# Rescheduling the VectorE softplus and per-head parameter chain around the activation split loop, and dropping one semaphore

A Trainium2 kernel in raw Bass, reviewed for correctness before it was run.

## The reference

~~~python
import jax, jax.numpy as jnp
from jax import lax
import numpy as np
D_MODEL = 2048
BATCH = 1
SEQ = 512
DEPTH = 1
PLE_DIM = 256
ATTN_HEADS = 8
HEAD_DIM = 128
ATTN_WIDTH = ATTN_HEADS * HEAD_DIM
MOBA_BLOCK = 256
MOBA_TOPK = 3
QUERY_CHUNK = 16
LRU_WIDTH = 1024
LRU_BLOCKS = 8
LRU_BLOCK_DIM = LRU_WIDTH // LRU_BLOCKS
CONV_WIDTH = 4
LRU_C = 8.0
EPS = 1e-6
NEG = -1e30
IN_SPLITS = (ATTN_WIDTH, ATTN_WIDTH, ATTN_WIDTH, ATTN_WIDTH, LRU_WIDTH, LRU_WIDTH, D_MODEL, D_MODEL)
D_IN = sum(IN_SPLITS)
kernel_name = "moba_rglru_gated_hybrid"
def rms_norm(x, g):
    xf = x.astype(jnp.float32)
    y = xf * lax.rsqrt(jnp.mean(xf * xf, axis=-1, keepdims=True) + EPS)
    return (y * g.astype(jnp.float32)).astype(x.dtype)
def moba_attention(q, k, v):
    B, S, H, Dh = q.shape
    nblk = -(-S // MOBA_BLOCK)
    S_pad = nblk * MOBA_BLOCK
    pad = ((0, 0), (0, S_pad - S), (0, 0), (0, 0))
    q, k, v = [jnp.pad(t, pad).transpose(0, 2, 1, 3) for t in (q, k, v)]
    kb = k.reshape(B, H, nblk, MOBA_BLOCK, Dh)
    vb = v.reshape(B, H, nblk, MOBA_BLOCK, Dh)
    k_mean = jnp.mean(kb.astype(jnp.float32), axis=3)
    gate = jnp.einsum('bhsd,bhnd->bhsn', q.astype(jnp.float32), k_mean)
    qblk = jnp.arange(S_pad) // MOBA_BLOCK
    past = jnp.arange(nblk)[None, :] < qblk[:, None]
    gate = jnp.where(past, gate, NEG)
    n_sel = min(MOBA_TOPK, max(nblk - 1, 1))
    _, sel = lax.top_k(gate, n_sel)
    sel_valid = sel < qblk[:, None]
    n_chunk = S_pad // QUERY_CHUNK
    def to_chunks(t):
        return jnp.moveaxis(t.reshape(B, H, n_chunk, QUERY_CHUNK, *t.shape[3:]), 2, 0)
    starts = jnp.arange(n_chunk, dtype=jnp.int32) * QUERY_CHUNK
    scale = Dh ** -0.5
    gather = jax.vmap(jax.vmap(lambda blocks, idx: blocks[idx]))
    def chunk_fn(args):
        qc, sc, vc, start = args
        cblk = start // MOBA_BLOCK
        k_own = lax.dynamic_index_in_dim(kb, cblk, axis=2, keepdims=False)
        v_own = lax.dynamic_index_in_dim(vb, cblk, axis=2, keepdims=False)
        k_sel = gather(kb, sc)
        v_sel = gather(vb, sc)
        s_own = jnp.einsum('bhqd,bhld->bhql', qc, k_own, preferred_element_type=jnp.float32) * scale
        qpos = start + jnp.arange(QUERY_CHUNK)
        kpos = cblk * MOBA_BLOCK + jnp.arange(MOBA_BLOCK)
        s_own = jnp.where(kpos[None, :] <= qpos[:, None], s_own, NEG)
        s_sel = jnp.einsum('bhqd,bhqkld->bhqkl', qc, k_sel, preferred_element_type=jnp.float32) * scale
        s_sel = jnp.where(vc[..., None], s_sel, NEG)
        s = jnp.concatenate([s_own, s_sel.reshape(B, H, QUERY_CHUNK, n_sel * MOBA_BLOCK)], axis=-1)
        pr = jax.nn.softmax(s, axis=-1).astype(v.dtype)
        p_own = pr[..., :MOBA_BLOCK]
        p_sel = pr[..., MOBA_BLOCK:].reshape(B, H, QUERY_CHUNK, n_sel, MOBA_BLOCK)
        return (jnp.einsum('bhql,bhld->bhqd', p_own, v_own)
                + jnp.einsum('bhqkl,bhqkld->bhqd', p_sel, v_sel))
    out = lax.map(chunk_fn, (to_chunks(q), to_chunks(sel), to_chunks(sel_valid), starts))
    out = jnp.moveaxis(out, 0, 2).reshape(B, H, S_pad, Dh)[:, :, :S]
    return out.transpose(0, 2, 1, 3)
def causal_depthwise_conv(x, w, b):
    y = lax.conv_general_dilated(x, w[:, None, :], window_strides=(1,),
                                 padding=[(CONV_WIDTH - 1, 0)],
                                 dimension_numbers=('NWC', 'WIO', 'NWC'),
                                 feature_group_count=x.shape[-1])
    return y + b
def rg_lru(x, w_r, b_r, w_i, b_i, lam):
    B, S, W = x.shape
    xb = x.reshape(B, S, LRU_BLOCKS, LRU_BLOCK_DIM)
    r = jax.nn.sigmoid(jnp.einsum('bsnd,nde->bsne', xb, w_r).reshape(B, S, W) + b_r)
    i = jax.nn.sigmoid(jnp.einsum('bsnd,nde->bsne', xb, w_i).reshape(B, S, W) + b_i)
    log_a = -LRU_C * r.astype(jnp.float32) * jax.nn.softplus(-lam.astype(jnp.float32))
    a = jnp.exp(log_a)
    mult = jnp.sqrt(-jnp.expm1(2.0 * log_a))
    u = mult * (i * x).astype(jnp.float32)
    def combine(left, right):
        a1, b1 = left
        a2, b2 = right
        return a1 * a2, a2 * b1 + b2
    _, h = lax.associative_scan(combine, (a, u), axis=1)
    return h.astype(x.dtype)
def setup_inputs(seed: int = 0) -> dict:
    key = jax.random.key(seed)
    ks = jax.random.split(key, 20)
    n = jax.random.normal
    f32 = jnp.float32
    u = jax.random.uniform(ks[11], (DEPTH, LRU_WIDTH), f32, 0.9, 0.999)
    s = u ** (1.0 / LRU_C)
    lru_lambda = jnp.log(s) - jnp.log1p(-s)
    return {
        "x": n(ks[0], (BATCH, SEQ, D_MODEL), f32),
        "p": n(ks[1], (DEPTH, BATCH, SEQ, PLE_DIM), f32),
        "norm_g": 1.0 + 0.02 * n(ks[2], (DEPTH, D_MODEL), f32),
        "w_in": n(ks[3], (DEPTH, D_MODEL, D_IN), f32) * D_MODEL ** -0.5,
        "q_norm_g": 1.0 + 0.02 * n(ks[4], (DEPTH, HEAD_DIM), f32),
        "k_norm_g": 1.0 + 0.02 * n(ks[5], (DEPTH, HEAD_DIM), f32),
        "conv_w": n(ks[6], (DEPTH, CONV_WIDTH, LRU_WIDTH), f32) * CONV_WIDTH ** -0.5,
        "conv_b": 0.01 * n(ks[7], (DEPTH, LRU_WIDTH), f32),
        "lru_wr": n(ks[8], (DEPTH, LRU_BLOCKS, LRU_BLOCK_DIM, LRU_BLOCK_DIM), f32) * LRU_BLOCK_DIM ** -0.5,
        "lru_br": 0.01 * n(ks[9], (DEPTH, LRU_WIDTH), f32),
        "lru_wi": n(ks[10], (DEPTH, LRU_BLOCKS, LRU_BLOCK_DIM, LRU_BLOCK_DIM), f32) * LRU_BLOCK_DIM ** -0.5,
        "lru_bi": 0.01 * n(ks[12], (DEPTH, LRU_WIDTH), f32),
        "lru_lambda": lru_lambda,
        "w_up_attn": n(ks[13], (DEPTH, ATTN_WIDTH, D_MODEL), f32) * ATTN_WIDTH ** -0.5,
        "w_up_lru": n(ks[14], (DEPTH, LRU_WIDTH, D_MODEL), f32) * LRU_WIDTH ** -0.5,
        "w_out": n(ks[15], (DEPTH, D_MODEL, D_MODEL), f32) * D_MODEL ** -0.5,
        "ple_norm_g": 1.0 + 0.02 * n(ks[16], (DEPTH, D_MODEL), f32),
        "w_ple_gate": n(ks[17], (DEPTH, D_MODEL, D_MODEL), f32) * D_MODEL ** -0.5,
        "b_ple_gate": 0.01 * n(ks[18], (DEPTH, D_MODEL), f32),
        "w_ple": n(ks[19], (DEPTH, PLE_DIM, D_MODEL), f32) * PLE_DIM ** -0.5,
    }
def reference(x, p, norm_g, w_in, q_norm_g, k_norm_g, conv_w, conv_b, lru_wr, lru_br,
              lru_wi, lru_bi, lru_lambda, w_up_attn, w_up_lru, w_out, ple_norm_g,
              w_ple_gate, b_ple_gate, w_ple):
    B, S, _ = x.shape
    split_points = [int(v) for v in np.cumsum(IN_SPLITS)[:-1]]
    for l in range(DEPTH):
        h = rms_norm(x, norm_g[l])
        proj = jnp.einsum('bsd,de->bse', h, w_in[l])
        q, k, v, g_attn, xr, g_lru, m_attn, m_lru = jnp.split(proj, split_points, axis=-1)
        q = rms_norm(q.reshape(B, S, ATTN_HEADS, HEAD_DIM), q_norm_g[l])
        k = rms_norm(k.reshape(B, S, ATTN_HEADS, HEAD_DIM), k_norm_g[l])
        v = v.reshape(B, S, ATTN_HEADS, HEAD_DIM)
        ya = moba_attention(q, k, v).reshape(B, S, ATTN_WIDTH) * jax.nn.silu(g_attn)
        xr = causal_depthwise_conv(xr, conv_w[l], conv_b[l])
        yb = rg_lru(xr, lru_wr[l], lru_br[l], lru_wi[l], lru_bi[l], lru_lambda[l]) * jax.nn.silu(g_lru)
        ua = jnp.einsum('bse,ed->bsd', ya, w_up_attn[l])
        ub = jnp.einsum('bse,ed->bsd', yb, w_up_lru[l])
        merged = jax.nn.sigmoid(m_attn) * ua + jax.nn.sigmoid(m_lru) * ub
        x = x + jnp.einsum('bsd,de->bse', merged, w_out[l])
        pg = jax.nn.sigmoid(jnp.einsum('bsd,de->bse', rms_norm(x, ple_norm_g[l]), w_ple_gate[l]) + b_ple_gate[l])
        x = x + jnp.einsum('bsk,kd->bsd', p[l], w_ple[l]) * pg
    return x
_drawn_inputs = setup_inputs
def setup_inputs(seed=0):
    import zlib
    import numpy as np
    out = dict(_drawn_inputs(seed))
    spreads = {}
    factors = {'norm_g': 8.0,
     'q_norm_g': 8.0,
     'k_norm_g': 8.0,
     'conv_b': 14.285,
     'lru_br': 64.0,
     'lru_bi': 64.0,
     'ple_norm_g': 64.0,
     'b_ple_gate': 64.0,
     'p': 3.145,
     'w_ple_gate': 4.711,
     'w_ple': 3.149}
    for name, (base, spread) in spreads.items():
        noise = np.random.default_rng([zlib.crc32(name.encode()), seed]).standard_normal(out[name].shape)
        drawn = base * np.exp(spread * noise) if base else spread * noise
        out[name] = __import__('jax').numpy.asarray(drawn.astype(out[name].dtype))
    for name, factor in factors.items():
        out[name] = (out[name] * factor).astype(out[name].dtype)
    return out
~~~

## The kernel before

This version passed the check below.

Parts that the change does not touch are left out, as marked.

~~~python
from contextlib import ExitStack
import concourse.bass as bass
from concourse import mybir
F32 = mybir.dt.float32
F32R = mybir.dt.float32r
BF16 = mybir.dt.bfloat16
ALU = mybir.AluOpType
ACT = mybir.ActivationFunctionType
AX_X = mybir.AxisListType.X
P = 128
SEQ = 512
TT = SEQ // P
DM = 2048
KC = DM // P
HEADS = 8
WIDTH = HEADS * P
PLE = 256
PC = PLE // P
CONV = 4
LRU_C = 8.0
EPS = 1e-6
NEG = -1e30
TINY = 2.0 ** -116
SCALE = float(P) ** -0.5
SLAB = 1024
STAGES = 4
SPLITS = 2
HALF = SLAB // P
PAIR = SLAB // SEQ
COLG = DM // SEQ
OFF_Q, OFF_K, OFF_V, OFF_GA, OFF_XR, OFF_GL = (i * WIDTH for i in range(6))
OFF_MA = 6 * WIDTH
OFF_ML = OFF_MA + DM
PARTS = (OFF_K, OFF_Q, OFF_V, OFF_XR, OFF_GA, OFF_GL)
A_SLABS = 2 * len(PARTS)
B_SLABS = 6
C_SLABS = KC // PAIR
B0 = HEADS * A_SLABS
C0 = B0 + KC * B_SLABS
P0 = C0 + COLG * C_SLABS
D0 = P0 + COLG
MERGED_PAIRS = (range(0, 2), range(2, 4), range(4, KC // 2))
END = D0 + COLG * C_SLABS
HROWS = 8
R_NORM = HEADS * HROWS
R_PLE = R_NORM + KC
R_QG = R_PLE + KC
R_KG = R_QG + 1
ROWS = R_KG + 1
H_CB, H_BR, H_BI, H_LAM, H_PC, H_NC = 4, 5, 6, 7, 8, 9
HCOLS = 10
ATANH = [1.0 / n for n in range(17, 1, -2)]
def layer(nc, x, p, norm_g, w_in, q_norm_g, k_norm_g, conv_w, conv_b, lru_wr, lru_br, lru_wi, lru_bi,
          lru_lambda, w_up_attn, w_up_lru, w_out, ple_norm_g, w_ple_gate, b_ple_gate, w_ple, out):
    ctx = ExitStack()
    with ctx:
        def sb(name, shape, dt=F32, stack=ctx):
            return stack.enter_context(nc.sbuf_tensor(name, shape, dt))
        def sem(name):
            return ctx.enter_context(nc.semaphore(name))
# ... lines 61 to 68 left out
        rows = sb("rows", [P, P])
        cols = sb("cols", [P, ROWS])
        head_par = sb("head_par", [P, HEADS, HCOLS])
        hp = sb("hp", [P, HCOLS])
        w_gates = sb("w_gates", [P, 2, P])
# ... lines 74 to 77 left out
        xc_lo = sb("xc_lo", [P, SEQ], F32R)
        sp = sb("sp", [P, 6, HEADS])
        eps = sb("eps", [P, 1])
        tiny = sb("tiny", [P, 1])
# ... lines 82 to 101 left out
        q_hi, q_lo, k_hi, k_lo = pT_hi[:, 0, :], pT_lo[:, 0, :], pT_hi[:, 1, :], pT_lo[:, 1, :]
        y_hi = sb("y_hi", [P, 2 * HEADS, SEQ], F32R)
        y_lo = sb("y_lo", [P, 2 * HEADS, SEQ], F32R)
        x1T_hi, x1T_lo = y_hi, y_lo
        WIDE = TT * DM
# ... lines 107 to 143 left out
        bank = [ctx.enter_context(nc.psum_tensor(f"bank{i}", [P, SEQ], F32)) for i in range(8)]
        x_banks = bank[2:6]
        main = bank[0:2]
        score = bank[2:4]
        turn = bank[4:6]
        pv_r, kb_i = bank[6], bank[7]
        loaded = [sem(f"loaded{i}") for i in range(STAGES)]
        slab_asked = sem("slab_asked")
        hi_ready = sem("hi_ready")
        slab_split = sem("slab_split")
        slab_used = sem("slab_used")
        const_ready = sem("const_ready")
        zero_ready = sem("zero_ready")
        par_loaded = sem("par_loaded")
        par_turned = sem("par_turned")
        cols_ready = sem("cols_ready")
        prep = sem("prep")
        consts_b = sem("consts_b")
        lam_exp = sem("lam_exp")
        head_par_ready = sem("head_par_ready")
        x_loaded = [sem(f"x_loaded{t}") for t in range(TT)]
        root_table = sem("root_table")
        x_sq = sem("x_sq")
        x_root = sem("x_root")
        x_inv = sem("x_inv")
        x_scaled = sem("x_scaled")
        x_turned = sem("x_turned")
        act_hi_ready = sem("act_hi_ready")
        act_lo_ready = sem("act_lo_ready")
        evac = [sem("evac0"), sem("evac1")]
        k_squared = sem("k_squared")
        k_root = sem("k_root")
        k_inv = sem("k_inv")
        k_spread = sem("k_spread")
        k_normed = sem("k_normed")
        k_hi_ready = sem("k_hi_ready")
        k_lo_ready = sem("k_lo_ready")
        q_hi_ready = sem("q_hi_ready")
        q_split = sem("q_split")
        k_sq_step = sem("k_sq_step")
        q_squared = sem("q_squared")
        q_summed = sem("q_summed")
        q_root = sem("q_root")
        q_inv = sem("q_inv")
        q_scale_ready = sem("q_scale_ready")
        v_turned = sem("v_turned")
        v_hi_ready = sem("v_hi_ready")
        v_ready = sem("v_ready")
        scores_ready = sem("scores_ready")
        max_ready = sem("max_ready")
        bias_ready = sem("bias_ready")
        exp_ready = sem("exp_ready")
        rsum_ready = sem("rsum_ready")
        probs_ready = sem("probs_ready")
        probs_turned = sem("probs_turned")
        probsT_hi_ready = sem("probsT_hi_ready")
        probsT_ready = sem("probsT_ready")
        pv_ready = sem("pv_ready")
        ya_ready = sem("ya_ready")
        ya_hi = sem("ya_hi")
        pad_ready = sem("pad_ready")
        hp_ready = sem("hp_ready")
        gates_loaded = sem("gates_loaded")
        conv_step = sem("conv_step")
        wg_hi_ready = sem("wg_hi_ready")
        wg_split = sem("wg_split")
        xc_hi_ready = sem("xc_hi_ready")
        xc_split = sem("xc_split")
        gates_turned = sem("gates_turned")
        r_ready = sem("r_ready")
        i_ready = sem("i_ready")
        a_ready = sem("a_ready")
        th_ready = sem("th_ready")
        a2_ready = sem("a2_ready")
        m2_ready = sem("m2_ready")
        ix_ready = sem("ix_ready")
        m_ready = sem("m_ready")
        u_ready = sem("u_ready")
        h_ready = sem("h_ready")
        ga_sig = sem("ga_sig")
        gl_sig = sem("gl_sig")
        gl_ready = sem("gl_ready")
        yb_ready = sem("yb_ready")
        yb_hi = sem("yb_hi")
        y_ready = sem("y_ready")
        ma_ready = sem("ma_ready")
        ml_ready = sem("ml_ready")
        ta_ready = sem("ta_ready")
        tl_ready = sem("tl_ready")
        merged_ready = sem("merged_ready")
        mg_hi = sem("mg_hi")
        mg_lo = sem("mg_lo")
        x_back = sem("x_back")
        p_loaded = sem("p_loaded")
        p_turned = sem("p_turned")
        p_hi = sem("p_hi")
        p_lo = sem("p_lo")
        x1_tile = sem("x1_tile")
        x1_added = sem("x1_added")
        x1_squared = sem("x1_squared")
        x1_kept = sem("x1_kept")
        x1_turned = sem("x1_turned")
        gain_ready = sem("gain_ready")
        x1T_hi_ready = sem("x1T_hi_ready")
        x1T_lo_ready = sem("x1T_lo_ready")
        x1_summed = sem("x1_summed")
        x1_root = sem("x1_root")
        x1_inv = sem("x1_inv")
        b_loaded = sem("b_loaded")
        ple_kept_even = sem("ple_kept_even")
        ple_kept_odd = sem("ple_kept_odd")
        z_tile = sem("z_tile")
        z_ready = sem("z_ready")
        sig_ready = sem("sig_ready")
        gated_ready = sem("gated_ready")
        out_ready = sem("out_ready")
        end_gated = sem("end_gated")
        end_ready = sem("end_ready")
        stored = sem("stored")
        block = ctx.enter_context(nc.Block())
        def slab_view(t, slot, chunks):
            return t[:, slot, :].rearrange("p (c n) -> p c n", c=chunks)
        def loads_of(g):
            return 16 * (g // STAGES + 1)
        @block.sync
        def _(sp_eng):
            def load(slot, free_at, src, chunks):
                sp_eng.wait_ge(slab_split, free_at)
                sp_eng.sem_inc(slab_asked, 1)
                sp_eng.dma_start(slab_view(stage, slot, chunks), src).then_inc(loaded[slot], 16)
            def k_rows(w, r0, n):
                return w[r0 * P:(r0 + n) * P, :].rearrange("(c p) n -> p c n", p=P)
            def load_x(t):
                sp_eng.dma_start(wide[:, t, :], x[0, t * P:(t + 1) * P, :]).then_inc(x_loaded[t], 16)
            load_x(0)
            for r, v in ((R_PLE, ple_norm_g), (R_NORM, norm_g)):
                sp_eng.dma_start(rows[r:r + KC, :], v[0].rearrange("(h d) -> h d", d=P)).then_inc(par_loaded, 16)
            load_x(1)
            sp_eng.dma_start(rows[R_QG:R_QG + 1, :], q_norm_g).then_inc(par_loaded, 16)
            sp_eng.dma_start(rows[R_KG:R_KG + 1, :], k_norm_g).then_inc(par_loaded, 16)
            load_x(2)
            load_x(3)
            with sp_eng.Fori(0, HEADS) as h:
                for s in range(A_SLABS):
                    src = k_rows(w_in[0], (s % 2) * HALF, HALF)[:, :, PARTS[s // 2]:][:, :, bass.ds(h * P, P)]
                    load(s % STAGES, h * A_SLABS + (s + 1), src, HALF)
                    if s == 2:
                        sp_eng.wait_ge(wg_split, h + 1)
                        sp_eng.dma_start(w_gates[:, 0, :], lru_wr[0, bass.ds(h, 1), :, :].rearrange("a d e -> d (a e)"))\
                            .then_inc(gates_loaded, 16)
                        sp_eng.dma_start(w_gates[:, 1, :], lru_wi[0, bass.ds(h, 1), :, :].rearrange("a d e -> d (a e)"))\
                            .then_inc(gates_loaded, 16)
            def pair(j):
                for u in range(2):
                    parts = [(w_in[0], 0, OFF_MA), (w_in[0], HALF, OFF_MA), (w_in[0], 0, OFF_ML),
                             (w_in[0], HALF, OFF_ML), (w_up_attn[0], 0, 0), (w_up_lru[0], 0, 0)]
                    for s, (w, r0, col) in enumerate(parts):
                        n = u * B_SLABS + s
                        load(n % STAGES, j * (2 * B_SLABS) + (B0 + n + 1),
                             k_rows(w, r0, HALF)[:, :, col + u * P:][:, :, bass.ds(j * (2 * P), P)], HALF)
            with sp_eng.Fori(0, KC // 2 - 1) as j:
                pair(j)
            sp_eng.wait_ge(y_ready, 2 * HEADS)
            sp_eng.dma_start(p_raw, p[0, 0].rearrange("(t p) n -> p t n", p=P)).then_inc(p_loaded, 16)
            pair(KC // 2 - 1)
# ... lines 309 to 335 left out
        def _(pool):
# ... lines 337 to 351 left out
            pool.memset(xr_pad[:, 0:4], 0.0).then_inc(pad_ready, 1)
            with pool.Fori(0, HEADS) as h:
                pool.wait_ge(q_summed, h + 1)
                pool.wait_ge(evac[0], h * 3 + 2)
# ... lines 356 to 364 left out
                pool.tensor_tensor(wg_lo[:, :, :], w_gates[:, :, :], wg_hi[:, :, :].bitcast(F32), ALU.subtract)\
                    .then_inc(wg_split, 1)
                pool.wait_ge(head_par_ready, 1)
                pool.tensor_copy(hp[:, :], head_par[:, bass.ds(h, 1), :].rearrange("p a c -> p (a c)"))\
                    .then_inc(hp_ready, 1)
                pool.wait_ge(evac[1], h * 3 + 2)
                pool.wait_ge(k_spread, h + 1)
                pool.tensor_tensor(sqT, qT, qT, ALU.mult).then_inc(q_squared, 1)
                q_gain = cols[:, R_QG:R_QG + 1].broadcast_to([P, SEQ])
                pool.tensor_tensor(sq_raw, qT, q_gain, ALU.mult)
                pool.tensor_tensor(q_hi, qT, q_gain, ALU.mult).then_inc(q_hi_ready, 1)
# ... lines 376 to 383 left out
            with pool.Fori(0, KC) as f:
                pool.wait_ge(tl_ready, f + 3)
                pool.tensor_tensor(merged[:, bass.ds(f, 1), :].rearrange("p a n -> p (a n)"), term_a, term_l, ALU.add)\
                    .then_inc(merged_ready, 1)
            with pool.Fori(0, COLG) as c:
                pool.wait_ge(x1_added, c * TT + TT)
                pool.tensor_copy(wide[:, :, bass.ds(c * SEQ, SEQ)], x1_new).then_inc(x1_kept, 1)
            def gate_tile(c, t):
# ... lines 392 to 395 left out
                pool.tensor_tensor(wide[:, t, bass.ds(c * SEQ, SEQ)], gated[:, t, :],
                                   wide[:, t, bass.ds(c * SEQ, SEQ)], ALU.add).then_inc(out_ready, 1)
            with pool.Fori(0, COLG - 1) as c:
                for t in range(TT):
# ... lines 400 to 403 left out
        def _(pe):
# ... lines 405 to 408 left out
            def column_slab(dst, slot, x_hi, x_lo, k0, first, last):
# ... lines 410 to 412 left out
                mm.then_inc(slab_used, 1)
            def row_slab(dsts, slot, x_hi, x_lo, k0, first, last, free=None, done=None):
                for t in range(TT):
                    tok = slice(t * P, (t + 1) * P)
                    if free is not None:
                        free(t)
                    for c in range(PAIR):
                        mm = product(dsts[t][:, :], x_hi[:, k0 + c, tok], x_lo[:, k0 + c, tok],
                                     slab_view(w_hi, slot, PAIR)[:, c, :], slab_view(w_lo, slot, PAIR)[:, c, :],
                                     first and c == 0, last and c == PAIR - 1)
                    if done is not None and t < TT - 1:
                        mm.then_inc(done, 1)
                mm.then_inc(slab_used, 1)
# ... lines 426 to 514 left out
            head(0, 2)
            with pe.Fori(1, HEADS) as h:
                head(h, 0)
            pe.wait_ge(ya_ready, HEADS)
            with pe.Fori(0, KC // 2) as j:
                for u in range(2):
                    for s in range(B_SLABS):
# ... lines 522 to 524 left out
                        if s in (2, 4, 5):
                            pe.wait_ge(evac[1], HEADS * 3 + 1)
                        if s >= 4:
                            pe.wait_ge(y_ready, 2 * HEADS)
                        pe.wait_ge(slab_split, j * (2 * B_SLABS) + (B0 + n + 1 + STAGES))
                        if s < 4:
                            column_slab(bank[4 * u + s // 2][:, :], n % SPLITS, act_hi, act_lo, (s % 2) * HALF,
                                        s % 2 == 0, s % 2 == 1)
                        else:
                            column_slab(bank[4 * u + s - 2][:, :], n % SPLITS, y_hi, y_lo, (s - 4) * HEADS, True, True)
            def turn_x1(c, banks):
                for i in range(TT):
# ... lines 537 to 545 left out
            def out_group(c, first):
                for s in range(C_SLABS):
# ... lines 548 to 550 left out
                    row_slab(bank[0:4], s % SPLITS, act_hi, act_lo, s * PAIR, s == 0, s == C_SLABS - 1,
                             free=(lambda t: pe.wait_ge(x1_added, c * TT + (t + 1 - TT))) if s == 0 and not first else None,
                             done=x1_tile if s == C_SLABS - 1 else None)
                    if s == 1 and first:
                        pe.wait_ge(ml_ready, KC)
# ... lines 556 to 565 left out
            for c in range(COLG):
# ... lines 567 to 571 left out
                pe.wait_ge(slab_split, P0 + c + 1 + STAGES)
                row_slab(banks, c % SPLITS, pT_hi, pT_lo, 0, True, True, free=ple_left(c - (c + 1) // 2) if c % 2 else None)
                if c == 0:
                    pe.wait_ge(x1_added, TT * COLG)
                    turn_x1(COLG, bank[0:4])
            with pe.Fori(0, COLG) as c:
                for s in range(C_SLABS):
                    pe.wait_ge(slab_split, c * C_SLABS + (D0 + s + 1 + STAGES))
                    row_slab(bank[0:4], s % SPLITS, x1T_hi, x1T_lo, s * PAIR, s == 0, s == C_SLABS - 1,
                             free=(lambda t: pe.wait_ge(z_ready, c * TT + (t + 1))) if s == 0 else None,
                             done=z_tile if s == C_SLABS - 1 else None)
        @block.scalar
        def _(act):
            def split_hi(slot, split, staged, free_at):
                act.wait_ge(loaded[slot], staged)
                if free_at is not None:
                    act.wait_ge(slab_used, free_at)
                act.copy(w_hi[:, split, :], stage[:, slot, :]).then_inc(hi_ready, 1)
            act.dma_start(rows[0:CONV * HEADS, :], conv_w[0].rearrange("k (h d) -> (k h) d", d=P)).then_inc(par_loaded, 16)
            for k, v in ((H_CB, conv_b), (H_BR, lru_br), (H_BI, lru_bi), (H_LAM, lru_lambda)):
                act.dma_start(rows[k * HEADS:(k + 1) * HEADS, :], v[0].rearrange("(h d) -> h d", d=P))\
                    .then_inc(par_loaded, 16)
            act.wait_ge(const_ready, 1)
            act.activation(x_std[:, 0:1], eps[:, :], ACT.Sqrt).then_inc(root_table, 1)
            act.wait_ge(root_table, 1)
            for t in range(TT):
# ... lines 598 to 602 left out
                act.activation(x_std[:, t:t + 1], x_ss[:, t:t + 1], ACT.Sqrt, scale=1.0 / DM, bias=eps[:, :])\
                    .then_inc(x_root, 1)
            split_hi(0, 0, loads_of(0), None)
            act.wait_ge(cols_ready, 1)
            for c in range(KC):
                act.wait_ge(x_turned, c + 1)
                act.activation(act_hi[:, c, :], x_banks[c % 4][:, :], ACT.Identity,
                               scale=cols[:, R_NORM + c:R_NORM + c + 1]).then_inc(act_hi_ready, 1)
                if c == 3:
                    split_hi(1, 1, loads_of(1), None)
                if c == 4:
                    act.activation(sp[:, 2, :], sp[:, 1, :], ACT.Exp, scale=-1.0).then_inc(lam_exp, 1)
            with act.Fori(0, HEADS) as h:
                for s in range(A_SLABS):
                    g = s + 2
# ... lines 618 to 644 left out
                    if s == 9:
# ... lines 646 to 656 left out
                        act.wait_ge(r_ready, h + 1)
                        act.activation(a_s, r_s, ACT.Exp, scale=hp[:, H_NC:H_NC + 1]).then_inc(a_ready, 1)
                        act.activation(m_s, r_s, ACT.Tanh, scale=hp[:, H_PC:H_PC + 1]).then_inc(th_ready, 1)
                    if s == 10:
                        act.wait_ge(m2_ready, h + 1)
# ... lines 662 to 664 left out
                    if s == 11:
                        act.wait_ge(slab_used, h * A_SLABS + 12)
                        act.activation(gl_s, main[1][:, :], ACT.Sigmoid).then_inc(gl_sig, 1)
                        act.wait_ge(yb_ready, h + 1)
                        act.copy(y_hi[:, bass.ds(h + HEADS, 1), :].rearrange("p a n -> p (a n)"), y_new).then_inc(yb_hi, 1)
            def split_merged_hi(pairs):
                for i in pairs:
# ... lines 672 to 700 left out
            def turned_hi(c, banks):
                for i in range(TT):
                    act.wait_ge(x1_turned, c * TT + (i + 1 - TT))
                    act.copy(gain[:, i:i + 1], cols[:, bass.ds(c * TT + (R_PLE - TT + i), 1)]).then_inc(gain_ready, 1)
                    act.wait_ge(gain_ready, c * TT + (i + 1 - TT))
                    act.activation(x1T_hi[:, bass.ds(c * TT + (i - TT), 1), :].rearrange("p a n -> p (a n)"),
# ... lines 707 to 715 left out
                            act.dma_start(wide[:, t, :], x[0, t * P:(t + 1) * P, :]).then_inc(x_back, 16)
                    if s == 1 and first:
                        act.wait_ge(p_turned, 1)
                        for i in range(PC):
                            act.copy(pT_hi[:, i, :], bank[4 + i][:, :]).then_inc(p_hi, 1)
                    if s == 1 and not first:
                        turned_hi(c, bank[4:8])
                square_x1(c, first)
            out_slots(0, True)
            with act.Fori(1, COLG) as c:
                out_slots(c, False)
            act.wait_ge(slab_used, P0)
            act.dma_start(b_gate[:, :], b_ple_gate.partition_broadcast(P)).then_inc(b_loaded, 16)
            for c in range(COLG):
                g = P0 + c + 2
                split_hi(g % STAGES, g % SPLITS, loads_of(g), P0 + c + 1)
                banks = bank[0:4] if c == 2 else bank[4:8]
                for t in range(0, TT, 2):
                    act.copy(ple[:, t, c * SEQ:(c + 1) * SEQ], banks[t][:, :]).then_inc(ple_kept_even, 1)
                if c == 0:
                    turned_hi(COLG, bank[0:4])
                if c == 1:
                    act.wait_ge(x1_summed, 1)
                    act.activation(x1_std[:, :], x1_tot[:, :], ACT.Sqrt, scale=1.0 / DM, bias=eps[:, :])\
                        .then_inc(x1_root, 1)
            def gate_slots(c, last):
                for s in range(C_SLABS - (2 if last else 0)):
                    g = D0 + s + 2
                    split_hi(g % STAGES, g % SPLITS, c * (16 * C_SLABS // STAGES) + loads_of(g),
                             c * C_SLABS + (D0 + s + 1))
                for t in range(TT):
                    act.wait_ge(z_ready, c * TT + (TT + t + 1))
                    act.activation(gated[:, t, :], gated[:, t, :], ACT.Sigmoid).then_inc(sig_ready, 1)
            with act.Fori(0, COLG - 1) as c:
                gate_slots(c, False)
            gate_slots(COLG - 1, True)
        @block.vector
        def _(dve):
            def split_lo(slot, split, done):
                dve.wait_ge(hi_ready, done)
                dve.tensor_tensor(w_lo[:, split, :], stage[:, slot, :], w_hi[:, split, :].bitcast(F32), ALU.subtract)\
                    .then_inc(slab_split, 1)
            steps = [0]
            def chain(ins):
                steps[0] += 1
                ins.then_inc(prep, 1)
                dve.wait_ge(prep, steps[0])
            dve.sem_inc(slab_split, STAGES)
            dve.sem_inc(evac[0], 1)
            dve.sem_inc(evac[1], 1)
            dve.sem_inc(gates_turned, 1)
            dve.sem_inc(wg_split, 1)
            dve.sem_inc(q_summed, 1)
            dve.sem_inc(ta_ready, 1)
            dve.sem_inc(tl_ready, 2)
            dve.sem_inc(merged_ready, 1)
            dve.sem_inc(x1T_lo_ready, 1)
            lam = cols[:, H_LAM * HEADS:(H_LAM + 1) * HEADS]
            neg, mag, z, den, s_, s2 = (sp[:, i, :] for i in range(6))
            for t in range(TT):
                dve.wait_ge(x_root, t + 1)
                dve.reciprocal(x_rstd[:, t:t + 1], x_std[:, t:t + 1]).then_inc(x_inv, 1)
                dve.wait_ge(x_inv, t + 1)
                for part in (slice(0, SEQ), slice(SEQ, DM)):
                    dve.tensor_scalar(wide[:, t, part], wide[:, t, part], x_rstd[:, t:t + 1], None, ALU.mult)\
                        .then_inc(x_scaled, 1)
                if t == 2:
                    dve.wait_ge(par_turned, 1)
                    chain(dve.tensor_copy(cols[:, :], bank[7][:, 0:ROWS]))
                    chain(dve.tensor_scalar(neg, lam, -1.0, None, ALU.mult))
                    dve.tensor_tensor(mag, lam, neg, ALU.max).then_inc(cols_ready, 1)
            split_lo(0, 0, 1)
            for c in range(KC):
                dve.wait_ge(act_hi_ready, c + 1)
                dve.scalar_tensor_tensor(out=act_lo[:, c, :], in0=x_banks[c % 4][:, :],
                                         scalar=cols[:, R_NORM + c:R_NORM + c + 1],
                                         in1=act_hi[:, c, :].bitcast(F32), op0=ALU.mult, op1=ALU.subtract)\
                    .then_inc(act_lo_ready, 1)
                if c == 3:
                    split_lo(1, 1, 2)
                if c == 5:
                    dve.wait_ge(lam_exp, 1)
                    chain(dve.tensor_scalar(den, z, 2.0, None, ALU.add))
                    chain(dve.reciprocal(mag, den))
                if c == 6:
                    chain(dve.tensor_tensor(s_, z, mag, ALU.mult))
                    chain(dve.tensor_tensor(s2, s_, s_, ALU.mult))
                if c == 7:
                    chain(dve.tensor_scalar(den, s2, ATANH[0], None, ALU.mult))
                if 7 <= c < 7 + len(ATANH) // 2:
                    for a in ATANH[max(2 * (c - 7), 1):2 * (c - 6)]:
                        chain(dve.scalar_tensor_tensor(out=den, in0=den, scalar=a, in1=s2, op0=ALU.add, op1=ALU.mult))
                if c == 11:
                    chain(dve.scalar_tensor_tensor(out=den, in0=den, scalar=1.0, in1=s_, op0=ALU.add, op1=ALU.mult))
                    chain(dve.tensor_scalar(den, den, 2.0, None, ALU.mult))
                if c == 12:
                    chain(dve.scalar_tensor_tensor(out=den, in0=neg, scalar=0.0, in1=den, op0=ALU.max, op1=ALU.add))
                    chain(dve.tensor_copy(head_par[:, :, 0:HROWS],
                                          cols[:, 0:HEADS * HROWS].rearrange("p (c h) -> p h c", h=HEADS)))
                if c == 13:
                    chain(dve.tensor_scalar(head_par[:, :, H_PC], den, LRU_C, None, ALU.mult))
                    dve.tensor_scalar(head_par[:, :, H_NC], den, -LRU_C, None, ALU.mult).then_inc(head_par_ready, 1)
            def probs_lo(h, t, src):
                blocks = (slice(None), slice(0, t + 1), slice(t * P, (t + 1) * P))
                dve.wait_ge(probsT_hi_ready, h * TT + max(t + 1, 2))
                dve.tensor_tensor(probsT_lo[blocks], src.rearrange("p (b n) -> p b n", b=t + 1),
                                  probsT_hi[blocks].bitcast(F32), ALU.subtract).then_inc(probsT_ready, 1)
            with dve.Fori(0, HEADS) as h:
                for s in range(A_SLABS):
                    g = s + 2
                    if s == 1:
                        dve.wait_ge(slab_used, h * A_SLABS + 2)
                        dve.tensor_copy(kT, main[0][:, :]).then_inc(evac[0], 1)
                    split_lo(g % STAGES, g % SPLITS, h * A_SLABS + (g + 1))
                    if s == 2:
                        dve.wait_ge(k_root, h + 1)
                        dve.reciprocal(k_rms, k_rms).then_inc(k_inv, 1)
                        dve.wait_ge(k_inv, h + 1)
                        dve.scalar_tensor_tensor(out=kT, in0=kT, scalar=cols[:, R_KG:R_KG + 1], in1=k_rms,
                                                 op0=ALU.mult, op1=ALU.mult).then_inc(k_normed, 1)
                    if s == 3:
                        dve.wait_ge(slab_used, h * A_SLABS + 4)
                        dve.tensor_copy(qT, main[1][:, :]).then_inc(evac[1], 1)
                    if s == 4:
                        dve.wait_ge(q_root, h + 1)
                        dve.reciprocal(q_rstd[:, :], q_std[:, :]).then_inc(q_inv, 1)
                        dve.wait_ge(q_inv, h + 1)
                        dve.tensor_scalar(q_scale[:, :], q_rstd[:, :], SCALE, None, ALU.mult).then_inc(q_scale_ready, 1)
                    if s == 7:
                        dve.wait_ge(slab_used, h * A_SLABS + 8)
                        dve.tensor_copy(xr_pad[:, 4:4 + SEQ], main[1][:, :]).then_inc(evac[1], 1)
                        probs_lo(h, 0, turn[0][:, 0:P])
                        probs_lo(h, 1, turn[0][:, P:3 * P])
                    if s == 6:
                        dve.wait_ge(v_hi_ready, h + 1)
                        dve.tensor_tensor(v_lo, turn[1][:, :], v_hi.bitcast(F32), ALU.subtract).then_inc(v_ready, 1)
                    if s in (5, 7):
                        t0 = s - 5
                        for t in range(t0, t0 + 2):
                            dve.wait_ge(scores_ready, h * TT + (t + 1))
                            ins = dve.tensor_reduce(neg_max[:, t:t + 1], score[t % 2][:, 0:(t + 1) * P], AX_X, ALU.max,
                                                    negate=True)
                        ins.then_inc(max_ready, 1)
                        dve.wait_ge(max_ready, h * 2 + (t0 // 2 + 1))
                        dve.wait_ge(q_scale_ready, h + 1)
                        dve.tensor_tensor(exp_bias[:, t0:t0 + 2], neg_max[:, t0:t0 + 2], q_scale[:, t0:t0 + 2], ALU.mult)\
                            .then_inc(bias_ready, 1)
                    if s == 7:
                        dve.wait_ge(hp_ready, h + 1)
                        dve.wait_ge(pad_ready, 1)
                        dve.wait_ge(evac[1], h * 3 + 3)
                        dve.tensor_scalar(xc, xr_pad[:, 4:4 + SEQ], hp[:, 3:4], hp[:, H_CB:H_CB + 1], ALU.mult, ALU.add)\
                            .then_inc(conv_step, 1)
                        for k in range(CONV - 1):
                            dve.wait_ge(conv_step, h * CONV + (k + 1))
                            dve.scalar_tensor_tensor(out=xc, in0=xr_pad[:, k + 1:k + 1 + SEQ], scalar=hp[:, k:k + 1], in1=xc,
                                                     op0=ALU.mult, op1=ALU.add).then_inc(conv_step, 1)
                    if s in (6, 8):
                        t0 = s - 6
                        dve.wait_ge(exp_ready, h * TT + (t0 + 2))
                        dve.reciprocal(exp_rsum[:, t0:t0 + 2], exp_sum[:, t0:t0 + 2]).then_inc(rsum_ready, 1)
                        dve.wait_ge(rsum_ready, h * 2 + (t0 // 2 + 1))
                        for t in range(t0, t0 + 2):
                            dve.tensor_scalar(probs[t], probs[t], exp_rsum[:, t:t + 1], None, ALU.mult)\
                                .then_inc(probs_ready, 1)
                    if s == 9:
                        for t in range(2, TT):
                            probs_lo(h, t, turn[t - 2][:, 0:(t + 1) * P])
                        dve.wait_ge(ga_sig, h + 1)
                        dve.tensor_tensor(ga_s, ga_s, main[0][:, :], ALU.mult).then_inc(evac[0], 1)
                        dve.wait_ge(i_ready, h + 1)
                        dve.tensor_tensor(u_s, i_s, xc, ALU.mult).then_inc(ix_ready, 1)
                        dve.wait_ge(th_ready, h + 1)
                        dve.tensor_tensor(a2_s, a_s, a_s, ALU.mult).then_inc(a2_ready, 1)
                        dve.wait_ge(a2_ready, h + 1)
                        dve.scalar_tensor_tensor(out=m_s, in0=a2_s, scalar=1.0, in1=m_s, op0=ALU.add, op1=ALU.mult)\
                            .then_inc(m2_ready, 1)
                    if s == 10:
                        dve.wait_ge(evac[0], h * 3 + 4)
                        dve.wait_ge(pv_ready, h + 1)
                        dve.tensor_tensor(y_new, ga_s, pv_r[:, :], ALU.mult).then_inc(ya_ready, 1)
                        dve.wait_ge(ya_hi, h + 1)
# ... lines 898 to 903 left out
                        dve.wait_ge(u_ready, h + 1)
                        dve.tensor_tensor_scan(h_s, a_s, u_s, 0.0, ALU.mult, ALU.add).then_inc(h_ready, 1)
                    if s == 11:
                        dve.wait_ge(gl_sig, h + 1)
# ... lines 908 to 912 left out
                        dve.wait_ge(yb_hi, h + 1)
                        dve.tensor_tensor(y_lo[:, bass.ds(h + HEADS, 1), :].rearrange("p a n -> p (a n)"), y_new,
                                          y_hi[:, bass.ds(h + HEADS, 1), :].rearrange("p a n -> p (a n)").bitcast(F32),
                                          ALU.subtract).then_inc(y_ready, 1)
            def split_merged_lo(pairs):
# ... lines 918 to 949 left out
            def out_slots(c, first):
                for s in range(C_SLABS):
# ... lines 952 to 961 left out
                    if s == C_SLABS - 2:
# ... lines 963 to 968 left out
                        for t in range(TT):
                            if t < TT - 1:
                                dve.wait_ge(x1_tile, c * (TT - 1) + (t + 1))
                            else:
                                dve.wait_ge(slab_used, c * C_SLABS + (C0 + C_SLABS))
                            dve.tensor_tensor(x1_new[:, t, :], bank[t][:, :], wide[:, t, bass.ds(c * SEQ, SEQ)], ALU.add)\
                                .then_inc(x1_added, 1)
            out_slots(0, True)
            with dve.Fori(1, COLG) as c:
                out_slots(c, False)
            for c in range(COLG):
# ... lines 980 to 984 left out
                if c == 0:
                    turned_lo(COLG, bank[0:4])
                    dve.wait_ge(x1_squared, TT * COLG)
                    dve.tensor_reduce(x1_tot[:, :], x1_ss[:, :, :], AX_X, ALU.add).then_inc(x1_summed, 1)
                if c == 2:
                    dve.wait_ge(ple_kept_even, 2 * c + 2)
# ... lines 991 to 998 left out
            def gate_slots(c, last):
                for s in range(C_SLABS):
# ... lines 1001 to 1003 left out
                    if s == C_SLABS - 2:
                        for t in range(TT):
# ... lines 1006 to 1010 left out
                            dve.scalar_tensor_tensor(out=gated[:, t, :], in0=bank[t][:, :], scalar=x1_rstd[:, t:t + 1],
                                                     in1=b_gate[:, bass.ds(c * SEQ, SEQ)], op0=ALU.mult, op1=ALU.add)\
                                .then_inc(z_ready, 1)
            with dve.Fori(0, COLG - 1) as c:
# ... lines 1015 to 1017 left out
            for i, t in enumerate((2, 3)):
                dve.wait_ge(sig_ready, (COLG - 1) * TT + t + 1)
                dve.tensor_tensor(gated[:, t, :], gated[:, t, :], ple[:, t, part], ALU.mult).then_inc(end_gated, 1)
                dve.wait_ge(end_gated, i + 1)
                dve.tensor_tensor(wide[:, t, part], gated[:, t, :], wide[:, t, part], ALU.add).then_inc(end_ready, 1)
_INS = ["x", "p", "norm_g", "w_in", "q_norm_g", "k_norm_g", "conv_w", "conv_b", "lru_wr", "lru_br", "lru_wi", "lru_bi",
        "lru_lambda", "w_up_attn", "w_up_lru", "w_out", "ple_norm_g", "w_ple_gate", "b_ple_gate", "w_ple"]
def kernel(**inputs):
# ... lines 1026 to 1031 left out
    for name in _INS:
        a = _np.ascontiguousarray(inputs[name])
        arrays[f"in_{name}"] = a
        args.append(nc.dram_tensor(f"in_{name}", a.shape, _mybir.dt.from_np(a.dtype), kind="ExternalInput").ap())
    args.append(nc.dram_tensor("out_0", inputs["x"].shape, _mybir.dt.float32, kind="ExternalOutput").ap())
# ... lines 1037 to 1040 left out
~~~

## The change

The softplus of the LRU decay parameter is a serial chain of small VectorE steps interleaved with the sixteen `act_lo` splits. The change starts the chain one chunk later and places one series step in each chunk instead of two. The closing steps and the `head_par` fill move after the loop, so the splits that feed the first matmuls are held up less. The semaphore `gl_ready` is removed from the declarations.

~~~diff
--- before.py
+++ after.py
@@ -221,9 +221,8 @@
         u_ready = sem("u_ready")
         h_ready = sem("h_ready")
         ga_sig = sem("ga_sig")
         gl_sig = sem("gl_sig")
-        gl_ready = sem("gl_ready")
         yb_ready = sem("yb_ready")
         yb_hi = sem("yb_hi")
         y_ready = sem("y_ready")
         ma_ready = sem("ma_ready")
@@ -792,30 +791,26 @@
                                          in1=act_hi[:, c, :].bitcast(F32), op0=ALU.mult, op1=ALU.subtract)\
                     .then_inc(act_lo_ready, 1)
                 if c == 3:
                     split_lo(1, 1, 2)
-                if c == 5:
+                if c == 6:
                     dve.wait_ge(lam_exp, 1)
                     chain(dve.tensor_scalar(den, z, 2.0, None, ALU.add))
                     chain(dve.reciprocal(mag, den))
-                if c == 6:
+                if c == 7:
                     chain(dve.tensor_tensor(s_, z, mag, ALU.mult))
                     chain(dve.tensor_tensor(s2, s_, s_, ALU.mult))
-                if c == 7:
+                if c == 8:
                     chain(dve.tensor_scalar(den, s2, ATANH[0], None, ALU.mult))
-                if 7 <= c < 7 + len(ATANH) // 2:
-                    for a in ATANH[max(2 * (c - 7), 1):2 * (c - 6)]:
-                        chain(dve.scalar_tensor_tensor(out=den, in0=den, scalar=a, in1=s2, op0=ALU.add, op1=ALU.mult))
-                if c == 11:
-                    chain(dve.scalar_tensor_tensor(out=den, in0=den, scalar=1.0, in1=s_, op0=ALU.add, op1=ALU.mult))
-                    chain(dve.tensor_scalar(den, den, 2.0, None, ALU.mult))
-                if c == 12:
-                    chain(dve.scalar_tensor_tensor(out=den, in0=neg, scalar=0.0, in1=den, op0=ALU.max, op1=ALU.add))
-                    chain(dve.tensor_copy(head_par[:, :, 0:HROWS],
-                                          cols[:, 0:HEADS * HROWS].rearrange("p (c h) -> p h c", h=HEADS)))
-                if c == 13:
-                    chain(dve.tensor_scalar(head_par[:, :, H_PC], den, LRU_C, None, ALU.mult))
-                    dve.tensor_scalar(head_par[:, :, H_NC], den, -LRU_C, None, ALU.mult).then_inc(head_par_ready, 1)
+                if 8 <= c < 7 + len(ATANH):
+                    chain(dve.scalar_tensor_tensor(out=den, in0=den, scalar=ATANH[c - 7], in1=s2,
+                                                   op0=ALU.add, op1=ALU.mult))
+            chain(dve.scalar_tensor_tensor(out=den, in0=den, scalar=1.0, in1=s_, op0=ALU.add, op1=ALU.mult))
+            chain(dve.tensor_scalar(den, den, 2.0, None, ALU.mult))
+            chain(dve.scalar_tensor_tensor(out=den, in0=neg, scalar=0.0, in1=den, op0=ALU.max, op1=ALU.add))
+            chain(dve.tensor_copy(head_par[:, :, 0:HROWS], cols[:, 0:HEADS * HROWS].rearrange("p (c h) -> p h c", h=HEADS)))
+            chain(dve.tensor_scalar(head_par[:, :, H_PC], den, LRU_C, None, ALU.mult))
+            dve.tensor_scalar(head_par[:, :, H_NC], den, -LRU_C, None, ALU.mult).then_inc(head_par_ready, 1)
             def probs_lo(h, t, src):
                 blocks = (slice(None), slice(0, t + 1), slice(t * P, (t + 1) * P))
                 dve.wait_ge(probsT_hi_ready, h * TT + max(t + 1, 2))
                 dve.tensor_tensor(probsT_lo[blocks], src.rearrange("p (b n) -> p b n", b=t + 1),
~~~

## The check

The check is the build for the chip, then a run in the instruction-level simulator with its race detector on. The run must end, and the outputs must be finite and agree with the reference within bounds. The ways it can end:

A. it passes
B. a data race: two accesses to the same memory (SBUF, PSUM or DRAM) that nothing orders, a PSUM bank conflict among them
C. a semaphore race: a wait that different increments can meet, or an increment or clear that is not ordered with a wait and can change what the wait sees
D. deadlock or hang: instructions wait on each other for ever, whether the build finds the cycle, the simulator stops, or the run times out
E. NaN or inf turns up in an output or on the way
F. wrong values: finite, but they differ from the reference by more than the check allows
G. a read of memory that was never written or still holds another tile's data, or an access out of bounds
H. the build refuses the kernel: no space, an operand or instruction that the hardware rules do not allow, or a check of the builder such as low-precision accumulation
I. the chip stops the program with an error

## The review, before the run

**Series steps and their order.** This is the riskiest part, because an off-by-one would give finite wrong values.
- `ATANH` comes from `range(17, 1, -2)` and has 8 entries, 1/17 to 1/3.
- Before, the steps were index 0 and 1 at c = 7, then 2–3, 4–5 and 6–7 at c = 8, 9, 10.
- After, `if c == 8` seeds `den` with `ATANH[0]`. Then `8 <= c < 7 + len(ATANH)` runs c = 8..14 with `ATANH[c - 7]`, which is indices 1..7.
- At c = 8 the seed precedes the index 1 step in program order. `KC` is 16, so c = 14 is reached.
- The closing `1.0`, doubling and `max` steps follow in the old order. The arithmetic is identical.

**Scratch `sp`.**
- `den` for `z + 2` is written at c = 6 and consumed by the reciprocal in the same trip. `s_` and `s2` come at c = 7, and `den` is reused at c = 8.
- Each moved step but the last, the `H_NC` write, goes through `chain`, which increments `prep` and waits for the running Python count, so every read after write among them has a completed wait.
- The loop is a Python `range`, so the counts are static. The number of chained calls is unchanged, and only VectorE touches `prep`.

**Handshake with ScalarE.**
- ScalarE writes `z` at its c = 4, after its `act_hi` copy, and increments `lam_exp`.
- VectorE now waits at c = 6, after `act_hi_ready` has reached 7. ScalarE issues that seventh copy after the Exp, so the wait cannot close a cycle.
- The reciprocal overwrites `mag`, which the Exp reads. It still comes after `dve.wait_ge(lam_exp, 1)`.

**`head_par` and `hp`.**
- The `tensor_copy` and the `H_PC` write are both chained before `H_NC`, which raises `head_par_ready` once.
- Pool waits for `head_par_ready` at 1 before copying into `hp`, so all ten columns are complete.
- The increment now comes after c = 15, which only adds ordering. `cols`, the source, has no later writer in the code shown.

**Deadlock.**
- The tail after the loop waits only on `prep`, which VectorE raises itself.
- Pool's first trip waits for `evac[0]` to reach 2, which VectorE gives at s = 1 of head 0, after the tail. VectorE needs `hp_ready` only at s = 7.
- `split_lo(0, 0, 1)` and `split_lo(1, 1, 2)` stay where they were, so the first two slabs reach TensorE as before. The third is merely later.

**PSUM banks.**
- The moved steps use only SBUF. The reads of `x_banks[c % 4]` keep their wait on `act_hi_ready` and their increment of `act_lo_ready`.
- No bank gains a reader or writer, and no wait that guarded a bank is removed.

**Removal of `gl_ready`.** This place deserves the least trust, because a remaining use in the omitted lines would be a Python name error at build.
- `evac[1]` starts at 1, and TensorE later waits for `HEADS * 3 + 1`, so each head must add three.
- The visible increments are q at s = 3 and xr at s = 7. The third must be the evacuation of `main[1]` at s = 11.
- The twin path for `g_attn` increments `evac[0]` and waits `evac[0], h * 3 + 4`, with no `ga_ready`. The same pattern at s = 11 leaves `gl_ready` with no job.
- The omitted lines are stated to be untouched, so this reads as a dead declaration.

**Shapes, bounds, uninitialised reads.** The operands are the same slices as before. `ATANH[c - 7]` stays within 1..7, and every `sp` row is written before it is read.

Chances: A 95%, B 1%, C 0.5%, D 1%, E 0.3%, F 0.7%, G 0.3%, H 1%, I 0.2%.

Forecast: A

## The result

The version passed the check.

## Which parts matter

Each of these was run through the same check:

- the change without its part at lines 225 to 225 (from `gl_ready = sem("gl_ready")`) of the kernel before: passed the check
- the change without its part at lines 796 to 796 (from `if c == 5:`) of the kernel before: passed the check
- the change without its part at lines 800 to 817 (from `if c == 6:`) of the kernel before: passed the check

## Why

The change moves a serial chain to other places in one engine's program. It stays right because its correctness rests on program order and on explicit waits, and, as long as the steps keep their order, not on which trip of the loop holds a step.

**Order of the chain.** Every moved step but the last, the `H_NC` write, goes through `chain`, which adds 1 to `prep` and then runs `dve.wait_ge(prep, steps[0])`. The loop is a Python `range`, so the count is fixed when the code is traced.
- Before and after, 17 chained steps lie in the affected region: two for `den` and `mag`, two for `s_` and `s2`, one seed, seven series steps and five closing steps.
- Two chained steps come earlier, at `t == 2`, so `prep` stands at 19 after this region in both versions, by the printed code.
- The Trainium skill, in "VectorE: DVE Perf Modes", says that VectorE's pipeline drain does not make a same-engine read after write safe. A series step that lost its `chain` would leave the next reader of `den` with no wait on that write (not run).

**Series indices.** `8 <= c < 7 + len(ATANH)` gives c = 8..14, and `ATANH[c - 7]` gives indices 1..7. The seed with `ATANH[0]` stands before the index 1 step in trip c = 8.
- With `ATANH[c - 8]` the 1/17 term would be used twice and 1/3 would be dropped. With an upper bound one lower, 1/3 would be dropped. Either gives finite but wrong values of softplus (not run; whether the check's bounds would catch it is not shown).
- `KC` is 16, so c = 14 is reached. A loop shorter than 15 trips would lose terms.

**Handshake with ScalarE.** `z` is written by the Exp in ScalarE's trip c = 4, which increments `lam_exp`. VectorE waits for it at c = 6 in place of c = 5, before it reads `z` and before the reciprocal overwrites `mag`, which the Exp reads.
- ScalarE issues the Exp before its copies for c = 5 and c = 6, and does not wait in between for a result of this chain in the printed code, so the wait is met.
- The variant that kept `if c == 5:` with the rest of the change passed, so the one-trip delay is not needed for correctness and does no harm.

**Publishing `head_par`.** The copy and the `H_PC` write are chained before the `H_NC` write, which raises `head_par_ready`. Pool runs `pool.wait_ge(head_par_ready, 1)` before it reads `head_par`. Had the increment sat on an earlier step, this wait alone would not have covered the columns written after it (not run).
- In code order the increment now stands after the `act_lo` loop and before VectorE's `dve.Fori(0, HEADS)`. The tail waits only on `prep`.
- VectorE's wait for Pool's `hp_ready` is at s = 7, and Pool's own earlier wait for `evac[0]` at 2 is met at s = 1; both stand after the increment, so the move adds no cycle.

**The middle block.** The variant that kept the old lines 800 to 817 passed with the chain starting at c = 6. There `den`, `mag`, `s_` and `s2` all run in one trip, still in program order. Together with the full change this shows that two placements of the series and of the tail both pass the check.

**`gl_ready`.** The build ran without the name, so no line that the builder executes uses it; a use would have been a Python name error. Keeping the declaration also passed.

**Not settled.** No run removed a wait or shifted an index, so the slips above rest on reading. No timing is shown, so nothing says whether the splits really wait less.

## On a chip

The pass does not show that softplus keeps the same accuracy on a chip: the Trainium skill, in "ScalarE: Activation LUTs", gives `exp` a measured error of up to 165 ULP for inputs in [1,2), and up to 187 ULP computed from the tables over [-10,10], and nothing shown says whether the simulator reproduces it. The gain in time that the new order aims at is not shown either, since no timing appears.

## The review in hindsight

The review forecast A and was right. The deciding step was the index count: "After, `if c == 8` seeds `den` with `ATANH[0]`", then c = 8..14 covering indices 1..7, with `KC` at 16. It was joined by the finding that the moved steps, all but the final `H_NC` write, still pass through `chain` with an unchanged number of calls.

Naming `gl_ready` as the least trusted place was sound, since the lines that could use it were left out. The argument from the missing third `evac[1]` increment was an inference about those lines; the build then confirmed that no executed use remains.

One small flaw: "The third is merely later" is not supported. The same number of chained steps stood before the third `split_lo` in both versions, and no timing is shown, so it may be later, equal or earlier. That does not touch correctness.

## What to carry to other kernels

When a serial chain is respread over the trips of an unrolled loop, list the table indices that each trip uses and check that the last trip exists. Then check that every step keeps its completion wait and that the publishing increment stays on the last write. Check as well that every consumer waits on that increment, that each moved step still comes after its inputs are ready and before its scratch is overwritten, and that no wait it passes depends on work that now comes later. A deleted semaphore needs a search for every use that the builder executes.
